# A change to a kernel

A Trainium2 kernel in raw Bass for eight cores. Each change is traced through the code before it is run; then its result is given, and at the end why.

## The inputs

From the reference program:

~~~python
D_MODEL = 1024
BATCH = 8
SEQ = 2048
DEPTH = 2
DEC_BATCH = 128
DEC_SEQ = 8
PAST_LEN = 16384
PAGE_SIZE = 128
N_EVEN = (DEPTH + 1) // 2
N_ODD = DEPTH // 2
D_POOL = D_MODEL // 2
POOL_WINDOWS = (2, 4, 8, 16)
N_POOL_GROUPS = len(POOL_WINDOWS)
POOL_GROUP_DIM = D_POOL // N_POOL_GROUPS
POOL_BUF = max(POOL_WINDOWS) - 1
D_DW = D_MODEL // 2
DW_WIDTH = 31
D_SC = D_MODEL
SC_WIDTH = 3
D_FF = 2816
PLE_DIM = 256
NORM_EPS = 1e-6
LN_EPS = 1e-5
kernel_name = "hybrid_pool_conformer_shortconv_decoder_step"
def setup_inputs(seed: int = 0) -> dict:
    key = jax.random.key(seed)
    ks = jax.random.split(key, 32)
    f32 = jnp.float32
    def nrm(k, shape, scale=1.0):
        return jax.random.normal(k, shape, f32) * scale
    def gain(k, shape):
        return 1.0 + 0.05 * jax.random.normal(k, shape, f32)
    return {
        "x_prompt": nrm(ks[0], (BATCH, SEQ, D_MODEL)),
        "x_sample": nrm(ks[1], (DEC_BATCH, DEC_SEQ, D_MODEL)),
        "state_pool": nrm(ks[2], (N_EVEN, DEC_BATCH, POOL_BUF, D_POOL)),
        "state_dwconv": nrm(ks[3], (N_EVEN, DEC_BATCH, DW_WIDTH - 1, D_DW)),
        "state_shortconv": nrm(ks[4], (N_ODD, DEC_BATCH, SC_WIDTH - 1, D_SC)),
        "p_prompt": nrm(ks[5], (DEPTH, BATCH, SEQ, PLE_DIM)),
        "p_sample": nrm(ks[6], (DEPTH, DEC_BATCH, DEC_SEQ, PLE_DIM)),
        "norm_ffn": gain(ks[7], (DEPTH, 2, D_MODEL)),
        "w_ffn_gate_up": nrm(ks[8], (DEPTH, 2, D_MODEL, 2 * D_FF), D_MODEL ** -0.5),
        "w_ffn_down": nrm(ks[9], (DEPTH, 2, D_FF, D_MODEL), D_FF ** -0.5),
        "norm_mix": gain(ks[10], (DEPTH, D_MODEL)),
        "w_in_even": nrm(ks[11], (N_EVEN, D_MODEL, D_POOL + 2 * D_DW), D_MODEL ** -0.5),
        "pool_proj": nrm(ks[12], (N_EVEN, N_POOL_GROUPS, POOL_GROUP_DIM, POOL_GROUP_DIM), POOL_GROUP_DIM ** -0.5),
        "pool_scale": gain(ks[13], (N_EVEN, D_POOL)),
        "dw_weight": nrm(ks[14], (N_EVEN, DW_WIDTH, D_DW), DW_WIDTH ** -0.5),
        "dw_bias": nrm(ks[15], (N_EVEN, D_DW), 0.02),
        "dw_ln_gain": gain(ks[16], (N_EVEN, D_DW)),
        "dw_ln_bias": nrm(ks[17], (N_EVEN, D_DW), 0.02),
        "w_out_even": nrm(ks[18], (N_EVEN, D_POOL + D_DW, D_MODEL), (D_POOL + D_DW) ** -0.5),
        "w_in_odd": nrm(ks[19], (N_ODD, D_MODEL, 3 * D_SC), D_MODEL ** -0.5),
        "sc_weight": nrm(ks[20], (N_ODD, SC_WIDTH, D_SC), SC_WIDTH ** -0.5),
        "w_out_odd": nrm(ks[21], (N_ODD, D_SC, D_MODEL), D_SC ** -0.5),
        "norm_ple": gain(ks[22], (DEPTH, D_MODEL)),
        "w_ple_gate": nrm(ks[23], (DEPTH, D_MODEL, D_MODEL), D_MODEL ** -0.5),
        "w_ple_proj": nrm(ks[24], (DEPTH, PLE_DIM, D_MODEL), PLE_DIM ** -0.5),
        "norm_ple_proj": gain(ks[25], (DEPTH, D_MODEL)),
        "norm_final": gain(ks[26], (D_MODEL,)),
    }
~~~

## The kernel

This version passes the check below. Parts that the changes do not touch are left out, as marked.

~~~python
import numpy as np
import contextlib
import concourse.bass as bass
import concourse.mybir as mybir
from concourse.bass_utils import run_bass_kernel_spmd
F32 = mybir.dt.float32
BF16 = mybir.dt.bfloat16
AF = mybir.ActivationFunctionType
ALU = mybir.AluOpType
NCORES = 8
D = 1024
DFF = 2816
SEQ = 2048
NS = 16
TS = 8
PLE = 256
TCOLS = SEQ + NS * TS
BLOCKS = [(0, 512), (512, 512), (1024, 512), (1536, 512), (2048, 128)]
NB = len(BLOCKS)
SB = NB - 1
NORM_EPS = 1e-6
LN_EPS = 1e-5
HPARTS = [list(range(0, 8)), list(range(8, 15)), list(range(15, 22))]
RINGC = 16384
NWSEM = 16
CG = 32
NSTEP = SEQ // 8
ROWC = NSTEP + NS
UCC = 4 + NSTEP + NS
CWN = 8
PCOL = {}
_pc = 0
def _padd(name, n):
    global _pc
    PCOL[name] = _pc
    _pc += n
# ... lines 37 to 45 left out
_padd("dw_bias", CG)
_padd("ln_gain", CG)
_padd("ln_bias", CG)
NPAR = _pc
EVEN_ORDER = [(0, 3), (1, 2), (2, 1), (3, 0)]
def weight_tile_list():
    tiles = []
    for l in range(2):
        def ffn(f):
            for pi, part in enumerate(HPARTS):
                for m in part:
                    tiles.append((("gu", l, f, m), 2048))
                if f == 1 and pi == 0:
                    tiles.append((("wpt", l), 2048))
                if f == 1 and pi == 2:
                    tiles.append((("plep", l), 2048))
                for mo in range(8):
                    tiles.append((("dn", l, f, pi, mo), len(part) * 128))
# ... lines 64 to 81 left out
def _kc(w):
    k, n = w.shape
    return w.reshape(k // 128, 128, n).transpose(1, 0, 2)
# ... lines 85 to 135 left out
def pack_params(inp):
    p = np.zeros((128, NPAR), np.float32)
    def put(name, vec):
        v = np.asarray(vec, np.float32).reshape(-1, 128).T
        p[:, PCOL[name]:PCOL[name] + v.shape[1]] = v
    def put_cg(name, vec):
        v = np.asarray(vec, np.float32).reshape(CG, 16).T
        p[:, PCOL[name]:PCOL[name] + CG] = np.repeat(v, 8, axis=0)
# ... lines 144 to 150 left out
    put_cg("dw_bias", inp["dw_bias"][0])
    put_cg("ln_gain", inp["dw_ln_gain"][0])
    put_cg("ln_bias", inp["dw_ln_bias"][0])
    sc = inp["sc_weight"][0]
    p[:, PCOL["sc_w"]:PCOL["sc_w"] + 24] = sc.T.reshape(8, 128, 3).transpose(1, 0, 2).reshape(128, 24)
    return p
def pack_conv(inp):
    dw = np.asarray(inp["dw_weight"][0], np.float32)
    out = np.zeros((16, 8, CG, 5, 8), np.float32)
    for q in range(8):
        for d in range(5):
            for p in range(8):
                k = 8 * d + q - p - 2
                if 0 <= k <= 30:
                    out[:, q, :, d, p] = dw[k].reshape(CG, 16).T
    return np.ascontiguousarray(out.reshape(128, CG, 40))
def _fm(a):
    t, f = a.shape
    return a.T.reshape(f // 128, 128, t).transpose(1, 0, 2)
def pack_core(inp, i):
# ... lines 171 to 178 left out
    def st(a):
        s, r, c = a.shape
        return np.ascontiguousarray(a.transpose(2, 1, 0).reshape(c // 128, 128, r * s).transpose(1, 0, 2))
    sd = inp["state_dwconv"][0, i * NS:(i + 1) * NS]
    sp = np.zeros((NS, 32, 512), np.float32)
    sp[:, 2:] = sd
    stc = sp.reshape(NS, 4, 8, CG, 16).transpose(4, 2, 3, 1, 0).reshape(128, CG, 4 * NS)
    return {
        "xT": np.ascontiguousarray(xT, dtype=np.float32),
        "pT": np.ascontiguousarray(pT.reshape(128, 4, TCOLS), dtype=np.float32),
        "st_pool": st(inp["state_pool"][0, i * NS:(i + 1) * NS]),
        "st_dw": st(sd),
# ... lines 191 to 193 left out
ENGS = ("pe", "act", "dve", "pool", "sp")
EPOCH = 30000
class Sched:
    def __init__(self):
        self.q = {e: [] for e in ENGS}
        self.cnt = {e: 0 for e in ENGS}
        self.segs = {}
        self.waited = {e: {} for e in ENGS}
        self.dma_cnt = {}
        self.arena = {}
        self.sem_names = set()
        self.label = ""
        self.pe_labels = []
        self.clock = {}
        self.tclock = {}
    def reg(self, handle, arena, base):
        self.arena[handle.name] = (arena, base, mybir.dt.size(handle.dtype))
    def region(self, ap):
        name = ap.tensor.name
        if name not in self.arena:
            return None
        arena, base, es = self.arena[name]
        pat = list(ap.ap)
        pstride = pat[0][0]
        off = ap.offset % pstride if pstride > 0 else ap.offset
        ext = 1
        for s, c in pat[1:]:
            ext += (c - 1) * s
        return arena, base + off * es, base + (off + ext) * es
# ... lines 223 to 236 left out
                new.append([slo, lo, w, list(rs)])
            if shi > hi:
                new.append([hi, shi, w, list(rs)])
            olo, ohi = max(slo, lo), min(shi, hi)
            if not is_write:
                new.append([olo, ohi, w, rs + [ticket]])
                covered.append((olo, ohi))
        if is_write:
            new.append([lo, hi, ticket, []])
        else:
            covered.sort()
            cur = lo
            for olo, ohi in covered:
                if olo > cur:
                    new.append([cur, olo, None, [ticket]])
                cur = max(cur, ohi)
            if cur < hi:
                new.append([cur, hi, None, [ticket]])
        self.segs[arena] = new
    def op(self, eng, fn, reads=(), writes=(), dma_sem=None, extra_deps=(), dma_total=None):
        if dma_sem is not None:
            n = self.dma_cnt.get(dma_sem, 0) + 1
            self.dma_cnt[dma_sem] = n
            ticket = (dma_sem, 0, 16 * (dma_total if dma_total is not None else n))
            self.sem_names.add(dma_sem)
        else:
            self.cnt[eng] += 1
            ep, v = divmod(self.cnt[eng] - 1, EPOCH)
            ticket = (f"{eng}_{ep}", ep, v + 1)
            self.sem_names.add(ticket[0])
        deps = set(extra_deps)
        for ap in reads:
            r = self.region(ap)
            if r is not None:
                self._access(r[0], r[1], r[2], ticket, False, deps)
        for ap in writes:
            r = self.region(ap)
            if r is not None:
                self._access(r[0], r[1], r[2], ticket, True, deps)
        deps.discard(ticket)
        best = {}
        for (s, ep, v) in deps:
            key = s.rsplit("_", 1)[0] if s.split("_")[0] in ENGS else s
            if key not in best or (ep, v) > best[key][1:]:
                best[key] = (s, ep, v)
        waits = []
        clk = self.clock.setdefault(eng, {})
        for key, (s, ep, v) in best.items():
            if eng == "pe" and key == "pe":
                continue
            if key != eng and clk.get(key, (-1, -1)) >= (ep, v):
                continue
            prev = self.waited[eng].get(key)
            if prev is not None and prev >= (ep, v):
                continue
            self.waited[eng][key] = (ep, v)
            waits.append((s, v))
            for k2, val in self.tclock.get((s, ep, v), {}).items():
                if k2 != eng and clk.get(k2, (-1, -1)) < val:
                    clk[k2] = val
            if key != eng and clk.get(key, (-1, -1)) < (ep, v):
                clk[key] = (ep, v)
        snap = dict(clk)
        own_key = ticket[0].rsplit("_", 1)[0] if ticket[0].split("_")[0] in ENGS else ticket[0]
        snap[own_key] = (ticket[1], ticket[2])
        self.tclock[ticket] = snap
        self.q[eng].append((waits, fn, ticket))
        return ticket
def build_program():
    nc = bass.Bass("TRN2", target_bir_lowering=False)
    S = Sched()
    wtiles = weight_tile_list()
    WTOT = sum(n for k, n in wtiles if k[0] != "cw")
    d_xT = nc.dram_tensor("xT", [128, 8, TCOLS], F32, kind="ExternalInput").ap()
    d_pT = nc.dram_tensor("pT", [128, 4, TCOLS], F32, kind="ExternalInput").ap()
    d_stp = nc.dram_tensor("st_pool", [128, 4, 15 * NS], F32, kind="ExternalInput").ap()
    d_stdw = nc.dram_tensor("st_dw", [128, 4, 30 * NS], F32, kind="ExternalInput").ap()
    d_stdc = nc.dram_tensor("st_dwc", [128, CG, 4 * NS], F32, kind="ExternalInput").ap()
    d_stsc = nc.dram_tensor("st_sc", [128, 8, 2 * NS], F32, kind="ExternalInput").ap()
    d_par = nc.dram_tensor("params", [128, NPAR], F32, kind="ExternalInput").ap()
    d_cvw = nc.dram_tensor("convw", [128, CG, 40], F32, kind="ExternalInput").ap()
    d_msk = nc.dram_tensor("masksin", [128, 256], F32, kind="ExternalInput").ap()
    d_gpr = nc.dram_tensor("gpprow", [128, 2, D], F32, kind="ExternalInput").ap()
    d_w = nc.dram_tensor("wts", [128, WTOT], F32, kind="ExternalInput").ap()
    d_u = nc.dram_tensor("u_pm", [512, 8, ROWC], BF16).ap()
    d_yb = nc.dram_tensor("yb_pm", [512, 8, ROWC], BF16).ap()
    d_yT = nc.dram_tensor("yT", [128, 8, TCOLS], F32, kind="ExternalOutput").ap()
    d_o_pp = nc.dram_tensor("o_pool_p", [128, 4, 15], F32, kind="ExternalOutput").ap()
    d_o_ps = nc.dram_tensor("o_pool_s", [128, 4, 15 * NS], F32, kind="ExternalOutput").ap()
    d_o_dp = nc.dram_tensor("o_dw_p", [128, 4, 30], F32, kind="ExternalOutput").ap()
    d_o_ds = nc.dram_tensor("o_dw_s", [128, 4, 30 * NS], F32, kind="ExternalOutput").ap()
    d_o_sp = nc.dram_tensor("o_sc_p", [128, 8, 2], F32, kind="ExternalOutput").ap()
    d_o_ss = nc.dram_tensor("o_sc_s", [128, 8, 2 * NS], F32, kind="ExternalOutput").ap()
    cur = [(nc.sbuf_base + 63) // 64 * 64]
    top = nc.sbuf_top
    def alloc(name, shape, dt, at=None):
        nbytes = int(np.prod(shape[1:])) * mybir.dt.size(dt)
        if at is None:
            off = cur[0]
            cur[0] += (nbytes + 63) // 64 * 64
            assert cur[0] <= top, (name, cur[0], top)
        else:
            off = at
        h = nc.alloc_sbuf_tensor_at(name, list(shape), dt, offset=off)
        S.reg(h, "sb", off)
        return h
    X = alloc("x", [128, 8, TCOLS], F32)
    h_off = cur[0]
    H = alloc("h", [128, 8, TCOLS], BF16)
    V = alloc("v", [128, CG, ROWC], F32, at=h_off)
    z0 = cur[0]
    cur[0] += 8 * TCOLS * 2 + 2 * TCOLS * 2
    HID = alloc("hid", [128, 8, TCOLS], BF16, at=z0)
    z1 = z0 + 4 * TCOLS * 2
    z2 = z0 + 8 * TCOLS * 2
    z3 = z2 + TCOLS * 2
    PT = alloc("pt", [128, 2, TCOLS], BF16, at=z2)
    YCAT = alloc("ycat", [128, 8, TCOLS], BF16, at=z0)
    STP = alloc("stp", [128, 3, 15 * NS], F32, at=z0)
    UFX = []
    for i_, o_ in enumerate((z3, z3 + 1024, z0 + 3 * 15 * NS * 4)):
        UFX.append((alloc(f"uf{i_}", [128, 128], F32, at=o_), alloc(f"xo{i_}", [128, 128], F32, at=o_ + 512)))
    HLD = [alloc(f"hld{i_}", [128, 512], F32, at=z0 + 6 * TCOLS * 2 + i_ * 2048) for i_ in range(4)]
    UC = alloc("uc", [128, CG, UCC], BF16, at=z1)
    ucs_off = z1 + CG * UCC * 2
    UCS = alloc("ucs", [128, CG, 4 * NS], BF16, at=ucs_off)
    assert ucs_off + CG * 4 * NS * 2 <= z3
    STSC = alloc("stsc", [128, 8, 2 * NS], F32, at=z2)
    YS = [alloc(f"ys{j}", [128, 8, ROWC], BF16, at=h_off + j * 8 * ROWC * 4) for j in range(4)]
    YST = [alloc("yst0", [128, 8, ROWC], BF16, at=z2), alloc("yst1", [128, 8, ROWC], BF16, at=z3)]
    VBQ = alloc("vbq", [128, 4, 2, ROWC], BF16, at=z3)
    US = [alloc("us0", [128, 8, ROWC], BF16, at=z1 + 3 * 8 * UCC * 2),
          alloc("us1", [128, 8, ROWC], BF16, at=z1 + 2 * 8 * UCC * 2),
          alloc("us2", [128, 8, ROWC], BF16, at=z3),
          alloc("us3", [128, 8, ROWC], BF16, at=z1 + 3 * 8 * UCC * 2)]
    RING = alloc("ring", [128, RINGC], BF16)
    PAR = alloc("par", [128, NPAR], F32)
    CVW = alloc("cvw", [128, CG, 40], BF16)
    ONES = alloc("ones", [128, 128], BF16)
    MASKS = alloc("masks", [128, 256], BF16)
    CMASK, QMASK = MASKS[:, 0:128], MASKS[:, 128:256]
    WPG = alloc("wpg", [128, 2, 256], BF16)
    RC = alloc("rc", [128, 16], F32)
    PTAIL = alloc("ptail", [128, 4, 16], F32)
    ZTAIL = alloc("ztail", [128, 8, 2], F32)
    STP0 = alloc("stp0", [128, 15 * NS], F32)
    O_DP = alloc("o_dp", [128, 4, 30], F32)
    NPB = 3
    PB = [alloc(f"pb{i}", [128, 512], BF16) for i in range(NPB)]
    SCW = 528
    NRS = [alloc(f"nrs{i}", [128, 512], F32) for i in range(2)]
    NSCR = (top - cur[0]) // (SCW * 4 + (-SCW * 4) % 64)
    scr_off = [cur[0] + i * ((SCW * 4 + 63) // 64 * 64) for i in range(NSCR)]
    SCR = [alloc(f"scr{i}", [128, SCW], F32) for i in range(NSCR)]
    SCRB = [alloc(f"scrb{i}", [128, 2 * SCW], BF16, at=scr_off[i]) for i in range(NSCR)]
    assert NSCR >= 8, NSCR
    nrs_i = [0]
    scr_i = [0]
    pb_i = [0]
    def scratch(bf=False):
        i = scr_i[0] % NSCR
        scr_i[0] += 1
        return SCRB[i] if bf else SCR[i]
    PS = []
    for i in range(8):
        p = nc.alloc_psum_tensor(f"ps{i}", [128, 512], F32)
        S.arena[p.name] = ("ps", i * 2048, 4)
        PS.append(p)
    ps_i = [0]
    banks = [list(PS)]
    def bank():
        p = banks[0][ps_i[0] % len(banks[0])]
        ps_i[0] += 1
        return p
    def pcol(name, c=0, n=1):
        return PAR[:, PCOL[name] + c:PCOL[name] + c + n]
    def act(out, in_, func, bias=None, scale=None):
        kw = {}
        rd = [in_]
        if bias is not None:
            kw["bias"] = bias
            if not isinstance(bias, float):
                rd.append(bias)
        if scale is not None:
            kw["scale"] = scale
            if not isinstance(scale, float):
                rd.append(scale)
        S.op("act", lambda e: e.activation(out=out, in_=in_, func=func, **kw), reads=rd, writes=[out])
    def inv_sqrt(out, in_, eps, scale):
        t = scratch()
        n = in_.shape[1]
        act(t[:, 0:n], in_, AF.Ln, bias=eps, scale=scale)
        act(out, t[:, 0:n], AF.Exp, scale=-0.5)
    def tt(eng, out, in0, in1, op):
        S.op(eng, lambda e: e.tensor_tensor(out=out, in0=in0, in1=in1, op=op), reads=[in0, in1], writes=[out])
    def dve_tt(out, in0, in1, op):
        tt("dve", out, in0, in1, op)
    def dve_stt(out, in0, scalar, in1, op0, op1):
        rd = [in0, in1] + ([] if isinstance(scalar, float) else [scalar])
        S.op("dve", lambda e: e.scalar_tensor_tensor(out=out, in0=in0, scalar=scalar, in1=in1, op0=op0, op1=op1),
             reads=rd, writes=[out])
    def dve_ts(out, in0, s1, op0):
        rd = [in0] + ([] if isinstance(s1, float) else [s1])
        S.op("dve", lambda e: e.tensor_scalar(out=out, in0=in0, scalar1=s1, scalar2=None, op0=op0),
             reads=rd, writes=[out])
    def dve_copy(out, in_):
        S.op("dve", lambda e: e.tensor_copy(out=out, in_=in_), reads=[in_], writes=[out])
    def dve_memset(out, val):
        S.op("dve", lambda e: e.memset(out, val), writes=[out])
    PE_FW = [None]
    pet = [0.0]
    def mm_multi(items, rd, wr):
        def fn(e):
            ins = None
            for i, (ps_ap, l, r, st, sp) in enumerate(items):
                ins = e.matmul(ps_ap, l, r, start=st, stop=sp)
                if i == 0 and PE_FW[0] is not None:
                    ins._wait_ge(*PE_FW[0])
                    PE_FW[0] = None
            return ins
        for (ps_ap, _, _, _, _) in items:
            pet[0] += max(56, int(np.prod(ps_ap.shape[1:])) / 2.4 + 3) / 1000.0
        S.pe_labels.extend([S.label] * len(items))
        S.op("pe", fn, reads=rd, writes=wr)
    def mm_group(ps_ap, pairs, start=True, stop=True):
        n = len(pairs)
        mm_multi([(ps_ap, l, r, start and i == 0, stop and i == n - 1) for i, (l, r) in enumerate(pairs)],
                 [a for pr in pairs for a in pr], [ps_ap])
    def mm_split(ps_ap, pairs):
        for i, pr in enumerate(pairs):
            mm_group(ps_ap, [pr], start=(i == 0), stop=(i == len(pairs) - 1))
    def dma(eng, out, in_, sem, total=None, extra=()):
        return S.op(eng, lambda e: e.dma_start(out=out, in_=in_), reads=[in_], writes=[out], dma_sem=sem,
                    dma_total=total, extra_deps=extra)
    def dma_group(eng, pairs, sem, extra=()):
        tot = S.dma_cnt.get(sem, 0) + len(pairs)
        tk = None
        for (out, in_) in pairs:
            tk = dma(eng, out, in_, sem, total=tot, extra=extra)
        return tk
    wt_off = {}
    o = 0
    for key, n in wtiles:
        wt_off[key] = (o, n)
        if key[0] != "cw":
            o += n
    class WStream:
        def __init__(self):
            self.pos = 0
            self.head = 0
            self.live = {}
            self.nd = 0
            self.last = {}
            self.tk = {}
            self.gate = ()
        def place(self, n):
            for a in [self.head, 0] + sorted(hi for _, hi in self.live.values()):
                if a + n <= RINGC and not any(a < hi and lo < a + n for lo, hi in self.live.values()):
                    return a
            return None
        def fill(self, upto=10 ** 6):
            while self.pos < min(upto, len(wtiles)):
# ... lines 499 to 508 left out
                self.nd += 1
                extra = list(self.gate)
                if s in self.last:
                    extra.append(self.last[s])
                off = wt_off[key][0]
                self.last[s] = dma("pool", RING[:, a:a + n], d_w[:, off:off + n], f"wsem{s}", extra=extra)
                self.tk[key] = self.last[s]
        def get(self, key):
            if key not in self.live:
                self.fill()
            assert key in self.live, ("no room for", key, self.live)
            a, b = self.live[key]
            return RING[:, a:b]
        def done(self, key):
            self.live.pop(key)
            self.fill()
    W = WStream()
    pend = []
    def _run(st):
        lab = S.label
        st[2]()
        S.label = lab
    stage = [0]
    def ensure(b):
        while any(st[0] <= (stage[0] - 1, b) for st in pend):
            _run(pend.pop(0))
    def tick(k=2, upto=NB):
        for _ in range(k):
            if not pend or pend[0][1] > pet[0] or pend[0][0] > (stage[0], upto):
                return
            _run(pend.pop(0))
    def push_norm(b, gname, SQ, delay=2.0, split=False, own=False):
# ... lines 541 to 543 left out
        def stats():
            S.label = "norm_" + gname
            pb = bank()
            (mm_split if split else mm_group)(pb[:, 0:n], [(ONES[:, :], SQ[:, c, c0:c0 + n]) for c in range(8)])
            rs = NRS[nrs_i[0] % 2]
            nrs_i[0] += 1
            inv_sqrt(rs[:, 0:n], pb[:, 0:n], NORM_EPS, 1.0 / D)
            box.append(rs)
        tag = (stage[0] - own, b)
        pend.append([tag, pet[0] + delay, stats])
        def mk(c):
            def scale():
                dst = X if final else H
                dve_stt(dst[:, c, c0:c0 + n], X[:, c, c0:c0 + n], pcol(gname, c), box[0][:, 0:n], ALU.mult, ALU.mult)
                if final:
                    dma("sp", d_yT[:, c, c0:c0 + n], X[:, c, c0:c0 + n], "ysem")
            return scale
        for c in range(8):
            pend.append([tag, 0.0, mk(c)])
    def square(SQ, c, b):
        c0, n = BLOCKS[b]
        act(SQ[:, c, c0:c0 + n], X[:, c, c0:c0 + n], AF.Square)
    def lead_order(nt, lead):
        return [(t, b) for b in range(NB) for t in range(lead)] + [(t, b) for t in range(lead, nt) for b in range(NB)]
    def load_x(b, gate=(), sems=None):
        c0, n = BLOCKS[b]
        pairs = [(X[:, c, c0:c0 + n], d_xT[:, c, c0:c0 + n]) for c in range(8)]
        if sems is None:
            return dma_group("sp", pairs, f"xsem{b}", extra=gate)
        return [dma("sp", o_, i_, f"{sems}_{c}", extra=gate) for c, (o_, i_) in enumerate(pairs)]
    dma("sp", PAR[:, :], d_par[:, :], "psem")
    x0_tk = load_x(0, sems="x0")
    dve_memset(ONES[:, :], 1.0)
# ... lines 577 to 583 left out
    W.fill(2)
    x1_tk = load_x(1, gate=(W.tk[("gu", 0, 0, 0)],), sems="x1")
    W.gate = (x1_tk[5],)
    W.fill(3)
    W.gate = ()
    W.fill()
    load_x(2, gate=(W.tk[("gu", 0, 0, 6)],))
    load_x(3)
    load_x(4)
    def squares_two(b):
        c0, n = BLOCKS[b]
        for c in range(8):
            if c % 2 == 0:
                square(H, c, b)
            else:
                dve_tt(H[:, c, c0:c0 + n], X[:, c, c0:c0 + n], X[:, c, c0:c0 + n], ALU.mult)
# ... lines 600 to 605 left out
    def late_loads():
        dma("sp", STP[:, :, :], d_stp[:, 1:4, :], "stsem1")
        dma("sp", STP0[:, :], d_stp[:, 0, :], "stsem2")
        dma("pool", UCS[:, :, :], d_stdc[:, :, :], "stsem3")
        dma("pool", CVW[:, :, :], d_cvw[:, :, :], "cvsem")
        dma("pool", MASKS[:, :], d_msk[:, :], "msksem")
        dma("sp", d_o_ps[:, :, 0:7 * NS], d_stp[:, :, 8 * NS:15 * NS], "osem_a")
        dma("sp", d_o_ds[:, :, 0:22 * NS], d_stdw[:, :, 8 * NS:30 * NS], "osem_b")
    def emb_hook(l, mo):
        lab = S.label
        S.label = f"embst{l}"
        if mo == 0:
            wt = W.get(("wpt", l)).rearrange("p (k n) -> p k n", k=8)
            for a in range(2):
                pb = bank()
                mm_group(pb[:, 0:256], [(wt[:, k, a * 128:(a + 1) * 128], wt[:, k, :]) for k in range(8)])
                act(WPG[:, a, :], pb[:, 0:256], AF.Copy)
            W.done(("wpt", l))
        if 2 <= mo <= 6:
# ... lines 625 to 641 left out
        S.label = lab
    emb_pr = []
    def load_pt(l):
        dma_group("pool", [(PT[:, a, :], d_pT[:, l * 2 + a, :]) for a in range(2)], f"ptsem{l}")
    def ffn(l, f, next_g, first=False):
        stage[0] += 1
        for pi, part in enumerate(HPARTS):
            nt = len(part)
            S.label = f"gu{l}{f}"
# ... lines 651 to 656 left out
            else:
                order = [(t, b) for t in range(nt) for b in range(NB)]
            last = {t: i for i, (t, b) in enumerate(order)}
            for oi, (t, b) in enumerate(order):
                ensure(b)
                wt = W.get(("gu", l, f, part[t])).rearrange("p (k n) -> p k n", k=8)
                c0, n = BLOCKS[b]
                pg, pu = bank(), bank()
# ... lines 665 to 667 left out
                sg = scratch()
                act(sg[:, 0:n], pg[:, 0:n], AF.Silu)
                dve_tt(HID[:, t, c0:c0 + n], pu[:, 0:n], sg[:, 0:n], ALU.mult)
                if first and pi == 0:
                    if oi == 1:
                        squares_two(1)
                    for b_ in {1: (1,), 12: (2,), 16: (3, 4)}.get(oi, ()):
                        push_norm(b_, next_first, H, delay=0.0, split=(b_ == 1), own=True)
                tick(4)
# ... lines 677 to 679 left out
            def dn_item(mo, b):
                c0, n = BLOCKS[b]
                wt = W.get(("dn", l, f, pi, mo))
                pb = bank()
                mm_group(pb[:, 0:n], [(wt[:, i * 128:(i + 1) * 128], HID[:, i, c0:c0 + n]) for i in range(nt)])
                dve_stt(X[:, mo, c0:c0 + n], pb[:, 0:n], 0.5, X[:, mo, c0:c0 + n], ALU.mult, ALU.add)
# ... lines 686 to 692 left out
            else:
                if f == 1:
                    wp = W.get(("plep", l)).rearrange("p (k n) -> p k n", k=2)
                    for hh in range(2):
                        gr = scratch()
                        dma("sp", gr[:, 0:512], d_gpr[:, l, hh * 512:(hh + 1) * 512], f"gpr{l}{hh}")
                        for k in range(2):
                            dve_stt(wp[:, k, hh * 512:(hh + 1) * 512], wp[:, k, hh * 512:(hh + 1) * 512], 0.5,
# ... lines 701 to 709 left out
    def even_mixer(next_g):
        stage[0] += 1
        nt = len(EVEN_ORDER)
        order = lead_order(nt, 2)
        last = {t: i for i, (t, b) in enumerate(order)}
        ppq = []
        dvt = [0.0]
        built = [0]
        def cw_ap(cg):
            cw = W.get(("cw",))
            i = cg % CWN
            return cw[:, i * 640:(i + 1) * 640].rearrange("p (d c) -> p d c", d=5)
        def build_cw(eng):
            cg = built[0]
            built[0] += 1
            out = cw_ap(cg).rearrange("p d (c q) -> p d c q", q=8)
            w = CVW[:, cg, :].rearrange("p (d q) -> p d q", d=5).unsqueeze(2).to_broadcast([128, 5, 16, 8])
            m = CMASK.rearrange("p (c q) -> p c q", q=8).unsqueeze(1).to_broadcast([128, 5, 16, 8])
            tt(eng, out, w, m, ALU.mult)
        def pad(j):
            a = UC[:, 8 * j:8 * j + 8, 0:4]
            S.op("pool", lambda e: e.memset(a, 0.0), writes=[a])
        def vg_item(j, b):
            c0, n = BLOCKS[b]
            wt = W.get(("vgxa", j)).rearrange("p (k n) -> p k n", k=8)
            pv, pg = bank(), bank()
            mm_group(pv[:, 0:n], [(wt[:, k, 0:128], H[:, k, c0:c0 + n]) for k in range(8)])
            mm_group(pg[:, 0:n], [(wt[:, k, 128:256], H[:, k, c0:c0 + n]) for k in range(8)])
            th, vh = scratch(), scratch()
            act(th[:, 0:n], pg[:, 0:n], AF.Tanh, scale=0.5)
            act(vh[:, 0:n], pv[:, 0:n], AF.Copy, scale=0.5)
            if b == SB:
                dst = US[j][:, :, NSTEP:ROWC]
                i0 = th[:, 0:n].rearrange("p (q s) -> p q s", q=8)
                i1 = vh[:, 0:n].rearrange("p (q s) -> p q s", q=8)
                uf = UFX[j][0] if j < 3 else scratch()
                dve_stt(uf[:, 0:n], th[:, 0:n], 1.0, vh[:, 0:n], ALU.add, ALU.mult)
                dma("sp", d_o_ds[:, j, 22 * NS:30 * NS], uf[:, 0:n], f"od{j}")
            else:
                s0 = c0 // 8
                dst = US[j][:, :, s0:s0 + 64]
                i0 = th[:, 0:n].rearrange("p (s q) -> p q s", q=8)
                i1 = vh[:, 0:n].rearrange("p (s q) -> p q s", q=8)
            dve_stt(dst, i0, 1.0, i1, ALU.add, ALU.mult)
            if b == SB - 1:
                dve_stt(O_DP[:, j, :], th[:, n - 30:n], 1.0, vh[:, n - 30:n], ALU.add, ALU.mult)
            dvt[0] = max(dvt[0], pet[0]) + 0.8
        def pool_item(c, b):
            c0, n = BLOCKS[b]
            is_s = b == SB
            wt = W.get(("vgxa", 3 - c)).rearrange("p (k n) -> p k n", k=8)
            pb = bank()
            mm_group(pb[:, 0:n], [(wt[:, k, 256:384], H[:, k, c0:c0 + n]) for k in range(8)])
            st = NS if is_s else 1
            P = 15 * st
            w = 2 << c
            xe = scratch()
            if is_s:
                dve_copy(xe[:, 0:P], STP[:, c - 1, :] if c else STP0[:, :])
            else:
                dve_copy(xe[:, 0:P], PTAIL[:, c, 0:15])
            act(xe[:, P:P + n], pb[:, 0:n], AF.Copy)
            if is_s:
                if c:
                    xo = UFX[3 - c][1]
                    act(xo[:, 0:n], pb[:, 0:n], AF.Copy)
                    dma("sp", d_o_ps[:, c, 7 * NS:15 * NS], xo[:, 0:n], f"op{c}")
                else:
                    dma("sp", d_o_ps[:, c, 7 * NS:15 * NS], xe[:, P:P + n], f"op{c}")
            else:
                dve_copy(PTAIL[:, c, 0:15], xe[:, n:n + 15])
            L = P + n
            src = xe
            step = 1
            while step < w:
                dst = scratch()
                lo = (2 * step - 1) * st
                dve_tt(dst[:, lo:L], src[:, lo:L], src[:, lo - step * st:L - step * st], ALU.add)
                src = dst
                step *= 2
            po = PB[pb_i[0] % NPB]
            pb_i[0] += 1
            dve_stt(po[:, 0:n], src[:, P:L], 1.0 / w, xe[:, P:L], ALU.mult, ALU.subtract)
            if b == 0:
                tmp = scratch()
                dve_tt(tmp[:, 0:w - 1], src[:, P:P + w - 1], RC[:, 0:w - 1], ALU.mult)
                dve_tt(po[:, 0:w - 1], tmp[:, 0:w - 1], xe[:, P:P + w - 1], ALU.subtract)
            dvt[0] = max(dvt[0], pet[0] + 0.8) + (n / 512.0) * (0.65 * (c + 1) + 0.9) + 0.5
            ppq.append((dvt[0] + 0.7, c, b, po))
        def pp_run(force=False):
            while ppq and (force or ppq[0][0] <= pet[0] or len(ppq) >= NPB):
                _, c, b, po = ppq.pop(0)
                c0, n = BLOCKS[b]
                lab = S.label
                S.label = "even_pp"
                wpp = W.get(("pp",))
                pq = bank()
                mm_group(pq[:, 0:n], [(wpp[:, c * 128:(c + 1) * 128], po[:, 0:n])])
                act(HID[:, c, c0:c0 + n], pq[:, 0:n], AF.Copy, scale=pcol("pool_scale", c))
                S.label = lab
        ucv = d_u.rearrange("(g c) q s -> (c q) g s", c=16)
        for oi, (t, b) in enumerate(order):
            ensure(b)
            j, c = EVEN_ORDER[t]
            S.label = "even_vg"
            vg_item(j, b)
            tick(3)
            pp_run()
            S.label = "even_xa"
            pool_item(c, b)
            tick(3)
            pp_run()
            if oi >= 6 and built[0] < CWN:
                build_cw("dve")
            if last[t] == oi:
                W.done(("vgxa", j))
                tk = dma("sp", d_u[j * 128:(j + 1) * 128, :, :], US[j][:, :, :], f"us{j}")
                g0 = 8 * j
                if j < 2:
                    pad(j)
                dma("sp", UC[:, g0:g0 + 8, 4:4 + ROWC], ucv[:, g0:g0 + 8, :], f"uc{j}", extra=(tk,))
        dma("sp", d_o_dp[:, :, :], O_DP[:, :, :], "odp")
        dma("sp", d_o_pp[:, :, :], PTAIL[:, :, 0:15], "opp")
        S.label = "even_conv"
        banks[0] = PS[0:6]
        p1, p2 = PS[6], PS[7]
        while built[0] < CWN:
            build_cw("dve")
        def conv(cg):
            w = cw_ap(cg)
            pb = bank()
            S.label = "even_conv"
            items = [(pb[:, 0:ROWC], w[:, 4, :], UC[:, cg, 4:4 + ROWC], True, False)]
            for d in range(4):
                items.append((pb[:, 0:NSTEP], w[:, d, :], UC[:, cg, d:d + NSTEP], False, False))
                items.append((pb[:, NSTEP:ROWC], w[:, d, :], UCS[:, cg, NS * d:NS * d + NS], False, d == 3))
            mm_multi(items, [w[:, :, :], UC[:, cg, :], UCS[:, cg, :]], [pb[:, 0:ROWC]])
            act(V[:, cg, :], pb[:, 0:ROWC], AF.Identity, bias=pcol("dw_bias", cg))
            S.op("pool", lambda e, o=VBQ[:, cg % 4, 0, :], i=V[:, cg, :]: e.tensor_copy(out=o, in_=i),
                 reads=[V[:, cg, :]], writes=[VBQ[:, cg % 4, 0, :]])
            if cg % 2 == 0:
                act(VBQ[:, cg % 4, 1, :], pb[:, 0:ROWC], AF.Square, bias=pcol("dw_bias", cg))
            else:
                dve_tt(VBQ[:, cg % 4, 1, :], V[:, cg, :], V[:, cg, :], ALU.mult)
        def stat(cg):
            S.label = "even_lnst"
            for i, p in enumerate((p1, p2)):
                mm_group(p[:, 0:ROWC], [(QMASK, VBQ[:, cg % 4, i, :])], start=(cg == 0), stop=(cg == CG - 1))
        LAG = 3
        for cg in range(CG):
            conv(cg)
            if cg == 8:
                pad(2)
                pad(3)
            if cg + CWN < CG:
                build_cw("dve")
            if cg >= LAG:
                stat(cg - LAG)
            if cg >= 4:
                pp_run()
        for cg in range(CG - LAG, CG):
            stat(cg)
        pp_run(True)
        W.done(("cw",))
        W.done(("pp",))
        S.label = "even_ln"
        mu, rs, msq, var = NRS[0], NRS[1], scratch(), scratch()
        n = ROWC
        dve_ts(mu[:, 0:n], p1[:, 0:n], 1.0 / 512, ALU.mult)
        dve_tt(msq[:, 0:n], mu[:, 0:n], mu[:, 0:n], ALU.mult)
        dve_stt(var[:, 0:n], p2[:, 0:n], 1.0 / 512, msq[:, 0:n], ALU.mult, ALU.subtract)
        dve_stt(var[:, 0:n], var[:, 0:n], 0.0, var[:, 0:n], ALU.max, ALU.max)
        inv_sqrt(rs[:, 0:n], var[:, 0:n], LN_EPS, 1.0)
        mub = mu[:, 0:n].unsqueeze(1).to_broadcast([128, 8, n])
        rsb = rs[:, 0:n].unsqueeze(1).to_broadcast([128, 8, n])
        banks[0] = list(PS)
        ysv = d_yb.rearrange("(g c) q s -> (c q) g s", c=16)
        def vj(j):
            return V[:, 8 * j:8 * j + 8, :]
        def ln_sub(j, eng):
            if eng == "pool":
                for g in range(8 * j, 8 * j + 8, 2):
                    tt(eng, V[:, g:g + 2, :], V[:, g:g + 2, :], mub[:, 0:2, :], ALU.subtract)
            else:
                tt(eng, vj(j), vj(j), mub, ALU.subtract)
        def ln_mul(j):
            dve_tt(vj(j), vj(j), rsb, ALU.mult)
            for g in range(8 * j, 8 * j + 8):
                act(YST[j % 2][:, g - 8 * j, :], V[:, g, :], AF.Silu, bias=pcol("ln_bias", g), scale=pcol("ln_gain", g))
            tk = dma("sp", ysv[:, 8 * j:8 * j + 8, :], YST[j % 2][:, :, :], f"yst{j}")
            dma("sp", YS[j][:, :, :], d_yb[j * 128:(j + 1) * 128, :, :], f"ys{j}", extra=(tk,))
        def to_time(j, eng):
            for b, (c0, n_) in enumerate(BLOCKS):
                dst = HID[:, 4 + j, c0:c0 + n_]
                if b == SB:
                    src = YS[j][:, :, NSTEP:ROWC]
                    dst = dst.rearrange("p (q s) -> p q s", q=8)
                else:
                    src = YS[j][:, :, c0 // 8:c0 // 8 + 64].rearrange("p q s -> p s q")
                    dst = dst.rearrange("p (s q) -> p s q", q=8)
                if eng == "act":
                    act(dst, src, AF.Copy)
                else:
                    S.op(eng, lambda e, o=dst, i=src: e.tensor_copy(out=o, in_=i), reads=[src], writes=[dst])
        S.label = "even_out"
        def out_item(mo, b, ks, hold=None):
            c0, n_ = BLOCKS[b]
            pb = bank()
            mm_group(pb[:, 0:n_], [(W.get(("oute", k))[:, mo * 128:(mo + 1) * 128], HID[:, k, c0:c0 + n_])
                                   for k in ks])
            xs = X[:, mo, c0:c0 + n_]
            if hold is not None:
                t = HLD[len(hold)] if len(hold) < 4 else scratch()
                act(t[:, 0:n_], pb[:, 0:n_], AF.Copy)
                hold.append((xs, t[:, 0:n_]))
            else:
                dve_tt(xs, pb[:, 0:n_], xs, ALU.add)
        held = []
        def drop(k):
            for _ in range(k):
                xs, t = held.pop(0)
                tt("pool", xs, xs, t, ALU.add)
        pre = [(mo, NB - 2) for mo in range(8)] + [(mo, b) for b in range(NB - 2) for mo in range(8)]
        for mo, b in pre[:12]:
            out_item(mo, b, range(4), hold=held)
        for j in range(4):
            ln_sub(j, "dve")
            ln_mul(j)
        to_time(0, "pool")
        drop(4)
        to_time(1, "pool")
        drop(8)
        for mo, b in pre[12:]:
            out_item(mo, b, range(4))
        to_time(2, "act")
        to_time(3, "act")
        for b in range(NB):
            for mo in range(8):
                out_item(mo, b, range(4, 8) if b < NB - 1 else range(8))
                square(H, mo, b)
                tick(2, 1)
            push_norm(b, next_g, H, delay=5.0)
        for k in range(8):
            W.done(("oute", k))
    def odd_mixer(next_g):
        stage[0] += 1
        S.label = "odd_in"
        order = lead_order(8, 2)
        last = {t: i for i, (t, b) in enumerate(order)}
        for oi, (c, b) in enumerate(order):
            ensure(b)
            wt = W.get(("ino", c)).rearrange("p (k n) -> p k n", k=8)
            c0, n = BLOCKS[b]
            is_s = b == SB
            st = NS if is_s else 1
            P = 2 * st
            pgb, pgc, pxv = bank(), bank(), bank()
            mm_group(pgc[:, 0:n], [(wt[:, k, 128:256], H[:, k, c0:c0 + n]) for k in range(8)])
            mm_group(pxv[:, 0:n], [(wt[:, k, 256:384], H[:, k, c0:c0 + n]) for k in range(8)])
            mm_group(pgb[:, 0:n], [(wt[:, k, 0:128], H[:, k, c0:c0 + n]) for k in range(8)])
            gcs, ze, a1 = scratch(), scratch(), scratch()
            act(gcs[:, 0:n], pgc[:, 0:n], AF.Copy)
            if is_s:
                dve_copy(ze[:, 0:P], STSC[:, c, :])
            else:
                dve_copy(ze[:, 0:P], ZTAIL[:, c, :])
            dve_tt(ze[:, P:P + n], pxv[:, 0:n], gcs[:, 0:n], ALU.mult)
            if is_s:
                dma("sp", d_o_ss[:, c, :], ze[:, P + 6 * NS:P + 8 * NS], f"oss{c}")
            else:
                dve_copy(ZTAIL[:, c, :], ze[:, n:n + 2])
            act(a1[:, 0:n], ze[:, 0:n], AF.Copy, scale=pcol("sc_w", c * 3 + 0))
            dve_stt(a1[:, 0:n], ze[:, st:st + n], pcol("sc_w", c * 3 + 1), a1[:, 0:n], ALU.mult, ALU.add)
            dve_stt(a1[:, 0:n], ze[:, 2 * st:2 * st + n], pcol("sc_w", c * 3 + 2), a1[:, 0:n], ALU.mult, ALU.add)
            dve_tt(YCAT[:, c, c0:c0 + n], pgb[:, 0:n], a1[:, 0:n], ALU.mult)
            tick(5)
            if last[c] == oi:
                W.done(("ino", c))
        dma("sp", d_o_sp[:, :, :], ZTAIL[:, :, :], "osp")
        S.label = "odd_out"
        for b in range(NB):
            c0, n = BLOCKS[b]
            for mo in range(8):
                wt = W.get(("outo", mo)).rearrange("p (k n) -> p k n", k=8)
                pb = bank()
                mm_group(pb[:, 0:n], [(wt[:, k, :], YCAT[:, k, c0:c0 + n]) for k in range(8)])
                dve_tt(X[:, mo, c0:c0 + n], pb[:, 0:n], X[:, mo, c0:c0 + n], ALU.add)
                square(H, mo, b)
                tick(2, 1)
                if b == NB - 1:
                    W.done(("outo", mo))
            push_norm(b, next_g, H)
    def ple(l, next_g):
        stage[0] += 1
        S.label = f"ple{l}"
        wp = W.get(("plep", l)).rearrange("p (k n) -> p k n", k=2)
        sqq = []
        for b in range(NB):
            c0, n = BLOCKS[b]
            ensure(b)
            for mo in range(8):
                wt = W.get(("pleg", l, mo)).rearrange("p (k n) -> p k n", k=8)
                pe_, pz = bank(), bank()
                mm_group(pe_[:, 0:n], [(wp[:, k, mo * 128:(mo + 1) * 128], PT[:, k, c0:c0 + n]) for k in range(2)])
                mm_group(pz[:, 0:n], [(wt[:, k, :], H[:, k, c0:c0 + n]) for k in range(8)])
                th, t1 = scratch(), scratch()
                act(th[:, 0:n], pz[:, 0:n], AF.Tanh, scale=0.5)
                dve_stt(t1[:, 0:n], th[:, 0:n], 1.0, pe_[:, 0:n], ALU.add, ALU.mult)
                tt("pool", X[:, mo, c0:c0 + n], X[:, mo, c0:c0 + n], t1[:, 0:n], ALU.add)
                sqq.append((mo, b))
                if len(sqq) > 3:
# ... lines 1021 to 1032 left out
    for l in range(2):
# ... lines 1034 to 1042 left out
        if l == 0:
            dma("sp", STSC[:, :, :], d_stsc[:, :, :], "stsem4")
    stage[0] += 1
    ensure(NB)
# ... lines 1047 to 1049 left out
    with contextlib.ExitStack() as stack:
        for sname in sem_list:
            sem_objs[sname] = stack.enter_context(nc.semaphore(sname))
        block = stack.enter_context(nc.Block())
        def run_engine(e, name):
            for waits, fn, ticket in S.q[name]:
                fused = None
                if name == "pe" and waits:
                    PE_FW[0] = (sem_objs[waits[-1][0]], waits[-1][1])
                    waits = waits[:-1]
                if name in ("act", "dve") and waits:
                    fused = waits[-1]
                    waits = waits[:-1]
# ... lines 1063 to 1069 left out
                else:
                    ins.then_inc(sem_objs[ticket[0]], 16)
            if name == "sp":
                for sn in out_sems:
                    e.wait_ge(sem_objs[sn], 16 * S.dma_cnt[sn])
        block.tensor(lambda e: run_engine(e, "pe"))
        block.scalar(lambda e: run_engine(e, "act"))
        block.vector(lambda e: run_engine(e, "dve"))
        block.gpsimd(lambda e: run_engine(e, "pool"))
        block.sync(lambda e: run_engine(e, "sp"))
    nc._pe_labels = S.pe_labels
    return nc
_CACHE = {}
def kernel(**inputs):
# ... lines 1084 to 1104 left out
    R = res.results
    def unfm(a):
        return a.transpose(2, 1, 0).reshape(a.shape[2], -1)
# ... lines 1108 to 1115 left out
    for i in range(NCORES):
        yT = np.asarray(R[i]["yT"])
        y_prompt[i] = unfm(yT[:, :, 0:SEQ])
        ys = unfm(yT[:, :, SEQ:TCOLS]).reshape(TS, NS, D).transpose(1, 0, 2)
        y_sample[i * NS:(i + 1) * NS] = ys
        def st_s(a, rows):
            return unfm(np.asarray(a)).reshape(rows, NS, -1).transpose(1, 0, 2)
# ... lines 1123 to 1130 left out
~~~

## The check

Each version is built for the chip and then run in the instruction-level simulator with its race detector on. The run must end, and the outputs must be finite and agree with the reference within bounds. A version can fail by a data race, a semaphore race, a deadlock, NaN or inf, wrong values, a read of memory that it has not written, or a refusal by the build. The simulator fills memory that was never written with NaN and refuses most reads of bytes that still belong to an earlier tile.

## Change 1, to the kernel above

~~~diff
--- before.py
+++ after.py
@@ -354,7 +354,7 @@
     YCAT = alloc("ycat", [128, 8, TCOLS], BF16, at=z0)
     STP = alloc("stp", [128, 3, 15 * NS], F32, at=z0)
     UFX = []
-    for i_, o_ in enumerate((z3, z3 + 1024, z0 + 3 * 15 * NS * 4)):
+    for i_, o_ in enumerate((z3, z0 + 2 * 15 * NS * 4, z0 + 2 * 15 * NS * 4 + 1024)):
         UFX.append((alloc(f"uf{i_}", [128, 128], F32, at=o_), alloc(f"xo{i_}", [128, 128], F32, at=o_ + 512)))
     HLD = [alloc(f"hld{i_}", [128, 512], F32, at=z0 + 6 * TCOLS * 2 + i_ * 2048) for i_ in range(4)]
     UC = alloc("uc", [128, CG, UCC], BF16, at=z1)
@@ -363,7 +363,8 @@
     assert ucs_off + CG * 4 * NS * 2 <= z3
     STSC = alloc("stsc", [128, 8, 2 * NS], F32, at=z2)
     YS = [alloc(f"ys{j}", [128, 8, ROWC], BF16, at=h_off + j * 8 * ROWC * 4) for j in range(4)]
-    YST = [alloc("yst0", [128, 8, ROWC], BF16, at=z2), alloc("yst1", [128, 8, ROWC], BF16, at=z3)]
+    YST = [alloc(f"yst{j}", [128, 8, ROWC], BF16, at=a_)
+           for j, a_ in enumerate((z1, z1 + TCOLS * 2, z2, z3))]
     VBQ = alloc("vbq", [128, 4, 2, ROWC], BF16, at=z3)
     US = [alloc("us0", [128, 8, ROWC], BF16, at=z1 + 3 * 8 * UCC * 2),
           alloc("us1", [128, 8, ROWC], BF16, at=z1 + 2 * 8 * UCC * 2),
@@ -858,9 +859,8 @@
         LAG = 3
         for cg in range(CG):
             conv(cg)
-            if cg == 8:
-                pad(2)
-                pad(3)
+            if cg in (12, 20):
+                pad(2 if cg == 12 else 3)
             if cg + CWN < CG:
                 build_cw("dve")
             if cg >= LAG:
@@ -894,10 +894,11 @@
                 tt(eng, vj(j), vj(j), mub, ALU.subtract)
         def ln_mul(j):
             dve_tt(vj(j), vj(j), rsb, ALU.mult)
-            for g in range(8 * j, 8 * j + 8):
-                act(YST[j % 2][:, g - 8 * j, :], V[:, g, :], AF.Silu, bias=pcol("ln_bias", g), scale=pcol("ln_gain", g))
-            tk = dma("sp", ysv[:, 8 * j:8 * j + 8, :], YST[j % 2][:, :, :], f"yst{j}")
-            dma("sp", YS[j][:, :, :], d_yb[j * 128:(j + 1) * 128, :, :], f"ys{j}", extra=(tk,))
+            for g in range(8):
+                act(YST[j][:, g, :], V[:, 8 * j + g, :], AF.Silu, bias=pcol("ln_bias", 8 * j + g),
+                    scale=pcol("ln_gain", 8 * j + g))
+                src = YST[j][:, g, :]
+                dma("sp", YS[j][16 * g:16 * g + 16, :, :], src, f"ys{j}", total=S.dma_cnt.get(f"ys{j}", 0) // 8 * 8 + 8)
         def to_time(j, eng):
             for b, (c0, n_) in enumerate(BLOCKS):
                 dst = HID[:, 4 + j, c0:c0 + n_]
~~~

### Trace

1. The diff, hunk by hunk.
   - UFX bases go from `z3, z3 + 1024, z0 + 2880` to `z3, z0 + 1920, z0 + 2944`. This touches uf1, xo1, uf2 and xo2.
   - YST goes from two buffers (z2, z3) to four, at z1, z1 + 4352, z2 and z3.
   - `pad(2)` and `pad(3)` move from cg == 8 to cg == 12 and cg == 20.
   - `ln_mul` drops the bounce through `d_yb` and the semaphores `yst{j}`. After each Silu it issues a DMA from `YST[j][:, g, :]` into `YS[j][16 * g:16 * g + 16, :, :]`, eight per j, on `ys{j}`.

2. Byte map. TCOLS is 2176, so one HID row is 4352 bytes. From z0: z1 = 17408, z2 = 34816, z3 = 39168, end 43520. ROWC = 272 and UCC = 276. UC is 32 * 276 * 2 = 17664 bytes, [17408, 35072). UCS is 4096 bytes, [35072, 39168). VBQ is [39168, 43520). STP is 3 * 240 * 4 = 2880 bytes, [0, 2880).

3. UFX. uf1 is [1920, 2432), xo1 [2432, 2944), uf2 [2944, 3456) and xo2 [3456, 3968). uf1 and xo1 now lie over `STP[:, 2, :]`, which is [1920, 2880). Is that slice still needed when uf1 is written? It is read by `dve_copy(xe[:, 0:P], STP[:, c - 1, :] ...)` with c = 3, which is t = 0. `lead_order(4, 2)` gives (0,4) then (1,4). At (0,4), `pool_item(3, 4)` reads STP[:, 2]; at (1,4), `vg_item(1, 4)` writes uf1. Both are DVE, in that order, and both go through tracked regions. c = 2 reads STP[:, 1] = [960, 1920) and c = 1 reads [0, 960), neither touched. Closed by the order of `order`.

4. HID[:, 0] is [0, 4352) and covers all these buffers. It is written by `pp_run` for c = 0 only, queued from t = 3. uf2 and xo2 are written at (2,4), before. The DMAs `od1`, `op2`, `od2` and `op1` read them with recorded tickets, so the later HID writes depend on them. No fault.

5. Pads. `pad(2)` writes UC groups 16 to 23, columns 0 to 3, and the first reader is conv(16). At cg = 12 the memset follows conv(12) and precedes conv(16). `pad(3)` at cg = 20 precedes conv(24). The DMA `uc{j}` fills columns 4 to 275 of those groups. Columns 0:4 lie inside the regions that `mm_multi` declares by `UC[:, cg, :]`, so PE waits for the pool ticket. Good.

6. YST placement. YST0 is [17408, 21760), exactly HID[:, 4]. YST1 is [21760, 26112), HID[:, 5]. YST2 is [34816, 39168), over the end of UC and UCS. YST3 is VBQ's range. Convolutions and stats precede in the emitted order, and their reads are declared. HLD runs from 26112 to 34304, clear of all four. `to_time(0, "pool")` writes HID[:, 4] after reading YS[0], and YST0's DMA reads are recorded too. Nothing is lost here.

7. Index mapping of the new DMA. The old path wrote partition (c q), group g to DRAM row 16g + c, then read DRAM row as partition. The new one sends source partition 8c + q to destination partition 16g + c, inner q. The source is [128, 272], 34816 elements. The destination is [16, 8, 272], 34816 elements, in the same order. The destination's partitions come from dim 0 and its later dims stay within the row, so it addresses legally under the Trainium skill's page on SBUF. Whether the builder accepts the two different ranks in one `dma_start` is not shown; the Trainium skill does not say, and the verdict does not rest on it.

8. Semaphore totals. `total=S.dma_cnt.get(f"ys{j}", 0) // 8 * 8 + 8` is evaluated before the increment. For g = 0 the count is 0, total 8; for g = 4 count 4, total 8; for g = 7 count 7, total 8. Every ticket is therefore ("ys0", 0, 128). Does the second DMA wait on the first through the overlapping YS range? `region` drops the partition by `ap.offset % pstride`, so all eight cover the same bytes, but `deps.discard(ticket)` removes the identical ticket. The DMAs do not wait on each other, and they write disjoint partitions. This part holds.

9. What else lies under YS[j]? `YS` is at `h_off + j * 8 * ROWC * 4`, and `V` is at h_off with 272 * 4 = 1088 bytes per group. YS[0] is 8 * 272 * 2 = 4352 bytes, so it covers V groups 0 to 3 exactly. Each DMA g writes all 4352 bytes of its 16 partitions. Formerly all eight Silu reads of V[:, 8j .. 8j+7] were emitted before the one write to YS[j]. Now the first write follows only the first read. Do the reads for g = 1, 2, 3 survive that?

10. Emission for j = 0 by hand:
    - act g = 0 reads V bytes [0, 1088) and writes YST0 [17408, 17952).
    - DMA g = 0 reads that slice and writes YS[0], V bytes [0, 4352). It waits for act g = 0 and for the `ln_mul` DVE product. `_access` with `is_write` ends in `new.append([lo, hi, ticket, []])`, so the last writer of [0, 4352) becomes ("ys0", 0, 128).
    - act g = 1 reads `V[:, 1, :]`, bytes [1088, 2176). Its segment's writer is ("ys0", 0, 128), a read-after-write dependency.

11. Could the wait be dropped? Part of `_access` is left out, but its segments carry the writer `w`, and read dependencies on writers are how every DMA load is awaited in this kernel. In `op`, the key of "ys0" is "ys0", since "ys0" is not in ENGS. ScalarE's clock holds nothing for ys0, and `waited` has no entry. So act g = 1 gets the wait ys0 >= 128.

12. Who brings ys0 to 128? Each DMA adds 16, so all eight must complete. DMA g = 1 reads `YST[0][:, 1, :]`, which act g = 1 writes, so it waits for act g = 1's ticket. Only DMA g = 0 can run, giving ys0 = 16. ScalarE's queue is strict FIFO, so nothing behind act g = 1 starts, and the SP queue stops at DMA g = 1. Acts g = 2 to 7 sit behind. The cycle is act g = 1 -> ys0 >= 128 -> DMA g = 1 -> act g = 1.

13. Correction to step 9's framing: the data is also spoiled, because DMA g = 0 would overwrite partitions 0 to 15 of V groups 1 to 3 before their Silu. The tracker's wait comes first, so that would never be seen as wrong values.

14. The remaining places. `d_yb` and `ysv` are now unused. In `to_time`, `src` is its own local. The `out_sems` and `run_engine` lines are partly left out and are not needed.

15. Weighing. UFX, pads, YST placement and ticket arithmetic hold. The fault is the aliasing of YS[j] with V groups 8j to 8j+3, combined with a per-group write that carries the eight-DMA total. It is met at j = 0, g = 1 on every schedule. A build refusal of the reshaping DMA remains possible but nothing printed supports it. The forecast is that ScalarE and SP wait on each other for ever in `even_ln`/`even_out`, and the run stops as a deadlock.

Verdict before the run: it deadlocks (chance of passing: 4 in 100).

### Result

The version deadlocked.

~~~text
DeadlockException: Deadlock detected!
simulate(): machine quiescent with 17 timeline(s) still parked — deadlock:
  core 0 I-15086: parked on SemWait { wait: SyncWait { sync_type: semaphore, id: 181, ant_name: Some("ys0"), wait_mode: sem_ge_imm, wait_value: Some(128), wait_reg: None }, receive_overhead_ns: 8 }
  core 0 I-17250: parked on SemWait { wait: SyncWait { sync_type: semaphore, id: 130, ant_name: Some("pool_0"), wait_mode: sem_ge_imm, wait_value: Some(79), wait_reg: None }, receive_overhead_ns: 11 }
  core 0 I-19748: parked on SemWait { wait: SyncWait { sync_type: semaphore, id: 100, ant_name: Some("act_0"), wait_mode: sem_ge_imm, wait_value: Some(325), wait_reg: None }, receive_overhead_ns: 8 }
[cut]
~~~

## Trying a fix

Steps 10 to 12 found it: the first line's `ys0` with wait value 128 is the wait of Silu g = 1 on eight DMAs of 16, seven of them still behind it. The later waits, `pool_0` and `act_0`, look like followers. The loop serves every j, so one split mends all four.

~~~diff
--- before.py
+++ after.py
@@ -898,4 +898,5 @@
                 act(YST[j][:, g, :], V[:, 8 * j + g, :], AF.Silu, bias=pcol("ln_bias", 8 * j + g),
                     scale=pcol("ln_gain", 8 * j + g))
+            for g in range(8):
                 src = YST[j][:, g, :]
                 dma("sp", YS[j][16 * g:16 * g + 16, :, :], src, f"ys{j}", total=S.dma_cnt.get(f"ys{j}", 0) // 8 * 8 + 8)
~~~

All eight Silus now take their tickets before any write to `YS[j]`, so none waits for `ys{j}`, and the first DMA waits for the reads of the V groups it overwrites. The others follow it on the SP queue. The total stays 8 * 16 = 128, and only `to_time` and later users wait for it. The remaining risk is the untried data path: the [128, 272] to [16, 8, 272] copy and the new buffer places. The build got as far as simulation, which favours a pass. Chance of passing: 88 in 100.

The patched version passed the check.

The patched version passed, so the wait is gone and the copy from [128, 272] to [16, 8, 272] gives right values in the simulator; it was not run on a chip. The patch cures the fault. Only the order of emission changed for all eight Silus: at run time the first DMA waits for the Silu for g = 3, since `YS[j]` covers four `V` groups, and a DMA for g = 4 to 7 waits for its own Silu. The DMAs for g = 0 to 3 may thus still overlap the Silus for g = 4 to 7. No run tested the UFX, pad or YST hunks alone.

## Why change 1 failed

The rule comes from the code: a write that carries a shared total may be emitted only after every producer of that total that reads the bytes the tracker gives the write has read them. The older kernel was protected by issuing its single `YS[j]` write after all eight Silus.

A chip (not run) would hang too, since the waits are real semaphore waits. DMA g = 0 writes partitions 0 to 15 of `V` groups 1 to 3 without waiting for their Silus, with or without that wait, so without it the Silus could read wrong values instead of hanging.

The trace in hindsight. The forecast was right, and by the right cause. Steps 9 to 12 decided it, and they hold. Step 11 leans on `_access`, which is partly left out; the printed wait supports it. The doubt in step 7 about differing ranks in one `dma_start` is settled for the build and simulator, since the failing version was built and the patched version passed with that line unchanged.

To carry over. When one write is split into several DMAs that share a completion total and are interleaved with their producers, check that no later producer reads bytes the tracker assigns to that destination; it would wait for a total that needs its own output.
